# A change to a kernel

A Trainium2 kernel in Tile. Each change is traced through the code before it is run; then its result is given, and at the end why.

## The inputs

From the reference program:

~~~python
D_MODEL = 1024
BATCH = 1
SEQ = 1024
DEPTH = 1
CHUNK = 64
N_LEFT_CHUNKS = 8
HEAD_DIM = 64
N_HEADS_A = 8
N_HEADS_B = 8
WIDTH_A = N_HEADS_A * HEAD_DIM
WIDTH_B = N_HEADS_B * HEAD_DIM
MIX_WIDTH = WIDTH_A + WIDTH_B
MAX_REL = 128
Q_BLOCK = 128
D_FF = 2816
CONV_WIDTH = 3
EPS = 1e-6
NEG_INF = -1e30
kernel_name = "hybrid_chunked_stickbreaking_convffn"
_drawn_inputs = setup_inputs
def setup_inputs(seed: int = 0) -> dict:
    key = jax.random.key(seed)
    ks = jax.random.split(key, 16)
    f32 = jnp.float32
    x = jax.random.normal(ks[0], (BATCH, SEQ, D_MODEL), f32)
    norm1_g = 1.0 + 0.02 * jax.random.normal(ks[1], (DEPTH, D_MODEL), f32)
    w_in = jax.random.normal(ks[2], (DEPTH, D_MODEL, 3 * MIX_WIDTH), f32) * D_MODEL ** -0.5
    rel_bias = 0.1 * jax.random.normal(ks[3], (DEPTH, N_HEADS_A, 2 * MAX_REL + 1), f32)
    norm_a_g = 1.0 + 0.02 * jax.random.normal(ks[4], (DEPTH, WIDTH_A), f32)
    norm_b_g = 1.0 + 0.02 * jax.random.normal(ks[5], (DEPTH, WIDTH_B), f32)
    w_out = jax.random.normal(ks[6], (DEPTH, MIX_WIDTH, D_MODEL), f32) * MIX_WIDTH ** -0.5
    norm2_g = 1.0 + 0.02 * jax.random.normal(ks[7], (DEPTH, D_MODEL), f32)
    w_ffn_in = jax.random.normal(ks[8], (DEPTH, D_MODEL, 2 * D_FF), f32) * D_MODEL ** -0.5
    conv_w = jax.random.normal(ks[9], (DEPTH, CONV_WIDTH, 2 * D_FF), f32) * CONV_WIDTH ** -0.5
    conv_b = 0.01 * jax.random.normal(ks[10], (DEPTH, 2 * D_FF), f32)
    w_ffn_out = jax.random.normal(ks[11], (DEPTH, D_FF, D_MODEL), f32) * D_FF ** -0.5
    final_g = 1.0 + 0.02 * jax.random.normal(ks[12], (D_MODEL,), f32)
    return {"x": x, "norm1_g": norm1_g, "w_in": w_in, "rel_bias": rel_bias,
            "norm_a_g": norm_a_g, "norm_b_g": norm_b_g, "w_out": w_out,
            "norm2_g": norm2_g, "w_ffn_in": w_ffn_in, "conv_w": conv_w,
            "conv_b": conv_b, "w_ffn_out": w_ffn_out, "final_g": final_g}
def setup_inputs(seed=0):
    import zlib
    import numpy as np
    out = dict(_drawn_inputs(seed))
    spreads = {}
    factors = {'norm_a_g': 5.319, 'norm_b_g': 5.129, 'norm2_g': 5.023, 'conv_b': 8.0, 'final_g': 2.887}
    for name, (base, spread) in spreads.items():
        noise = np.random.default_rng([zlib.crc32(name.encode()), seed]).standard_normal(out[name].shape)
        drawn = base * np.exp(spread * noise) if base else spread * noise
        out[name] = __import__('jax').numpy.asarray(drawn.astype(out[name].dtype))
    for name, factor in factors.items():
        out[name] = (out[name] * factor).astype(out[name].dtype)
    return out
~~~

## The kernel

This version passes the check below. Parts that the changes do not touch are left out, as marked.

~~~python
from contextlib import ExitStack, contextmanager
import concourse.bass as bass
import concourse.tile as tile
from concourse import mybir
from concourse._compat import with_exitstack
from concourse.masks import make_identity
F32 = mybir.dt.float32
F32R = mybir.dt.float32r
BF16 = mybir.dt.bfloat16
AF = mybir.ActivationFunctionType
ALU = mybir.AluOpType
AX = mybir.AxisListType
P = 128
T = 1024
D = 1024
KT = 8
G = 2
GW = 512
FF = 2816
NF = FF // P
EPS = 1e-6
# ... lines 22 to 28 stand in the diff
POOLD = (2, 6)
POOLM = (2,)
RATE_B, LEAD_B = 32.0, 8.0
RATES_A, LEAD_A = (27.0, 27.0, 27.5, 28.5), 4.0
DRAIN = 1.6
PAUSE = 0.66
LATE = 3
SQ_LAG = 2
WARM = 10
TAIL_A = (6, 8, 4)
X2_TAGS = ("x0", "x1", "x2", "x3", "x4", "x5", "h0", "l0")
H2_TAGS = {0: ("x6", "x7")}
C_G1, C_G2, C_GY, C_GF, C_W0, C_W1, C_W2, C_CB, C_TB = 0, 8, 16, 24, 32, 76, 120, 164, 208
# ... lines 42 to 45 left out
def tile_hybrid_block(
# ... lines 47 to 54 left out
    w_up: bass.AP,
    w_dn: bass.AP,
    outT: bass.AP,
):
    nc = tc.nc
    V, S, PE, GP = nc.vector, nc.scalar, nc.tensor, nc.gpsimd
    cp = ctx.enter_context(tc.tile_pool(name="cp", bufs=1))
    wp = ctx.enter_context(tc.tile_pool(name="wp", bufs=2))
    ps = ctx.enter_context(tc.tile_pool(name="ps", bufs=2, space=bass.MemoryType.PSUM))
    dp = ctx.enter_context(tc.tile_pool(name="dp", bufs=1, space=bass.MemoryType.DRAM))
    pools = {}
    @contextmanager
    def stage(name):
        with tc.tile_pool(
            name=f"{name}p", bufs=2, space=bass.MemoryType.PSUM, reuse_waits="tile"
        ) as pools["psum"]:
            with tc.tile_pool(name=f"{name}s", bufs=2, reuse_waits="tile") as pools["sbuf"]:
                yield
    def big(name):
        return pools["psum"].tile([P, 2 * GW], F32, tag="big", name=name)
    def zbank(name):
        return pools["psum"].tile([P, GW], F32, tag="z", name=name, bufs=4)
    def med(name):
        return ps.tile([P, GW], F32, tag="med", name=name)
    def pj(name):
        return ps.tile([P, GW], F32, tag="pj", name=name)
# ... lines 81 to 84 left out
    def c1(off):
        return cst[:, off : off + 1]
# ... lines 87 to 119 left out
    def sub(out, a, b, eng=None):
        (eng or V).tensor_tensor(out=out, in0=a, in1=r32(b), op=ALU.subtract)
    def split(hi, lo, src, eng=None):
        S.copy(hi, src)
        sub(lo, src, hi, eng)
    def weights(src, name, pool=wp, tags=("wh", "wl"), eng=None, raw=None, lo_eng=None, bufs=None):
        if raw is None:
            raw = wp.tile([P, D], F32, tag="wr", name=f"{name}_r", bufs=1)
        if src is not None:
            (eng or nc.sync).dma_start(raw, src)
        hi = pool.tile([P, D], F32R, tag=tags[0], name=f"{name}_h", bufs=bufs)
        lo = pool.tile([P, D], F32R, tag=tags[1], name=f"{name}_l", bufs=bufs)
        split(hi, lo, raw, lo_eng)
        return hi, lo
    def rows(g):
        return slice(g * GW, (g + 1) * GW)
    def mm3(outs, wh, wl, sl, mh, ml, first, last, groups=(0, 1)):
        for i, (w, t) in enumerate(((wh, mh), (wh, ml), (wl, mh))):
            for o, g in zip(outs, groups):
                PE.matmul(
                    o, w[:, sl], t[:, rows(g)],
                    start=first and i == 0, stop=last and i == 2,
                )
    def cols(k):
        return slice(k * P, (k + 1) * P)
    def root(r, sums, width):
        S.activation(r, sums, AF.Sqrt, bias=eps, scale=1.0 / width)
        V.reciprocal(r, r)
    def totals(sums, nc_, name):
        o = med(f"{name}_ms")
        for n, s in enumerate(sums):
            for c in range(nc_):
                PE.matmul(
                    o[:, 2 * c : 2 * c + 2], s[:, cols(c)], ones[:, :2],
# ... lines 154 to 156 left out
    def rstd(sums, c0, c1, width, rn, name):
        root(rn[:, c0:c1], totals(sums, c1 - c0, name), width)
    def across(ob, rn, c0, c1):
        for c in range(c0, c1):
            PE.transpose(ob[:, cols(c - c0)], rn[:, c : c + 1].to_broadcast([P, P]), ident)
    def spread(rn, c0, c1, rb, name):
        ob = med(f"{name}_rb")[:, : (c1 - c0) * P]
        across(ob, rn, c0, c1)
        S.copy(rb, ob)
# ... lines 166 to 168 left out
    rn1 = one("rn1", "rn1", shape=(P, 8))
    rn2 = one("rn2", "rn2", shape=(P, 8))
    rn3 = one("rn3", "rn3", shape=(P, 8))
    with tc.tile_pool(name="kp", bufs=2) as kp:
        rb1 = kp.tile([P, T], F32, tag="rb", name="rb1", bufs=1)
        def work(tag, name, dt=F32):
            return pools["sbuf"].tile([P, 2 * GW], dt, tag=tag, name=name)
        def half_work(tag, name, dt=F32, bufs=4):
            return pools["sbuf"].tile([P, GW], dt, tag=tag, name=name, bufs=bufs)
        def slot(k, name, dt=F32):
            return one(f"x{k}", name, dt, pool=cp if k < 8 else kp) if k < 8 else kp.tile(
                [P, T], dt, tag=f"x{k}", name=name, bufs=1
            )
        pe_order = tc.manual_schedule(engines={PE.engine})
        pe_order.__enter__()
        start = stage("start")
        start.__enter__()
        zero = kp.tile([P, 2 * GW], BF16, tag="tmp", name="zero")
        V.memset(zero, 0.0)
        warm = pj("warm")
        for _ in range(WARM):
            PE.matmul(warm, zero[:, :P], zero[:, :GW], start=True, stop=True)
        def preload(src, name, tag, pool=wp, tags=("wh", "wl"), bufs=None):
            return weights(src, name, pool, tags, raw=work(tag, f"{name}_r"), bufs=bufs)
        halves = (slice(0, GW), slice(GW, T))
        raw = work("wa", "q0_r")
        pre = {12: (wp.tile([P, D], F32R, tag="wh", name="q0_h"), wp.tile([P, D], F32R, tag="wl", name="q0_l"))}
        t0 = slot(0, "xin0")
        nc.sync.dma_start(raw[:, halves[0]], w_in[12][:, halves[0]])
        nc.sync.dma_start(t0[:, halves[0]], xT[0][:, halves[0]])
# ... lines 199 to 237 left out
        V.tensor_tensor(out=sums[0], in0=sums[0], in1=sums[1], op=ALU.add)
        pre[0] = preload(w_v[0], "v0_0", "wa", kp, ("y1", "y2"), 1)
        pre[1] = preload(w_v[1], "v0_1", "wb", kp, ("x10", "x11"), 1)
        def project(ct, outs, name):
            wh, wl = weights(w_in[ct], name, lo_eng=GP)
# ... lines 243 to 287 left out
        def project_qk(n):
            base, p = (12, n) if n < 4 else (0, n - 4)
            for ct, what, stack in ((base + p, "q", stack_q), (base + 4 + p, "k", stack_k)):
                outs = [pj(f"{what}{n}_p{g}") for g in range(G)]
                wh, wl = weights(w_in[ct], f"{what}{n}", lo_eng=GP)
# ... lines 293 to 297 left out
                for i, (g, k) in enumerate(steps):
# ... lines 299 to 301 left out
                    last = count[g] == KT
# ... lines 303 to 307 left out
        def project_v(n):
# ... lines 309 to 312 left out
            for half_t in range(2):
                os = [pj(f"v{n}_p{half_t}_{i}") for i in range(2)]
# ... lines 315 to 335 left out
        class BlockB:
# ... lines 337 to 342 left out
            def scores(self):
                qa, qb, ka, kb, la, lb = qk_of[self.n]
                d, c0, w, nm = self.d, self.c0, self.w, self.nm
# ... lines 346 to 373 left out
            def suffix(self):
                j, nm, c0, w = self.j, self.nm, self.c0, self.w
# ... lines 376 to 394 left out
                    self.e = kp.tile([P, GW], F32, tag="eb", name=f"e{nm}")
                    S.activation(self.e[:, :w], tt[:, c0:], AF.Exp, scale=-1.0)
            def output(self):
                j, nm, c0, w = self.j, self.nm, self.c0, self.w
# ... lines 399 to 414 left out
            bias = kp.tile([P, 2, 2 * P], F32, tag="eb", name=f"bias{p}")
# ... lines 416 to 423 left out
        class BlockA:
# ... lines 425 to 430 left out
            def scores(self, h):
# ... lines 432 to 434 left out
                bias, qs, nm = bias_of[p], cols(i), f"a{p}_{i}_{h}"
# ... lines 436 to 457 left out
                pr = pools["sbuf"].tile([P, 5 * P], F32, tag="ws", name=f"p{nm}", bufs=3)
# ... lines 459 to 468 left out
            def turn(self, h):
                nk, nm = self.nk, f"a{self.p}_{self.i}"
                m = min(nk, 4)
                if h == 0:
                    self.pt = pools["sbuf"].tile([P, 10, P], F32, tag="pt", name=f"pt{nm}")
# ... lines 474 to 511 left out
        x2, yh, yl, yb_of, yq_of, bias_of = {}, {}, {}, {}, {}, {}
# ... lines 513 to 545 left out
        def out_b(dps, before_g1=()):
            for dp in dps:
                wh, wl = weights(w_out[dp], f"wob{dp}")
# ... lines 549 to 573 left out
        tc.keep_in_program_order(S.preload_act_table_set("natural_log_exp_and_others"))
        for st, o in ((stack_q, oq), (stack_k, ok)):
            for _ in st(0, [o[:, rows(g)] for g in range(G)]):
                pass
            next(v0)
        start.__exit__(None, None, None)
        at = {"qk": -1, "av": -1}
        def filler():
            yield from v0
            for n in range(1, 8):
                if n % 2 == 0:
                    while at["av"] < n - 3:
                        yield None
                    yield from project_v(n)
                while at["qk"] < n - 2:
                    yield None
                yield from project_qk(n)
            while at["qk"] < 6:
                yield None
            yield from out_b(range(LATE), prepare_b(rbb_of[0], 1))
            while at["qk"] < 7:
                yield None
            yield from out_b(range(LATE, 4))
        fill = filler()
        done = [0.0]
        def run(amount):
            done[0] -= amount
            while done[0] < 0:
                c = next(fill, None)
                if c is None:
# ... lines 604 to 606 left out
        def need(n):
            def missing():
                return len(qk_of.get(n, ())) < 6 or n not in v_of
            while missing():
                c = next(fill)
                if c is not None:
# ... lines 613 to 616 left out
        x2_d = [dp.tile([P, T], F32, tag=f"x2{d}", name=f"x2d{d}") for d in range(KT)]
        with stage("b"):
            blocks = [
                BlockB(n, g, j) for n in range(4) for g in range(G) for j in range(4 * g + 4)
            ]
            run(LEAD_B)
            for b in range(len(blocks) + 2):
                cur = blocks[b] if b < len(blocks) else None
                step = (cur.cost * RATE_B if cur else DRAIN) / 3
                if cur:
                    if cur.g == 0 and cur.j == 0:
                        need(cur.n)
                        yb_of[cur.n] = kp.tile([P, T], F32, tag=f"y{(0, 1, 2, 1)[cur.n]}", name=f"y{cur.n}", bufs=1)
                        at["qk"] = cur.n - 1
                    cur.scores()
                    if b == len(blocks) - 1:
                        at["qk"] = 3
# ... lines 634 to 637 left out
                if 0 <= b - 2 < len(blocks):
                    o = blocks[b - 2]
                    o.output()
                    if o.g == 1 and o.j == 7:
                        n, y = o.n, yb_of[o.n]
                        at["av"] = n
                        nc.sync.dma_start(spill[n], y)
                        for g in range(G):
                            S.activation(y[:, rows(g)], y[:, rows(g)], AF.Square)
# ... lines 647 to 650 left out
        a_stage.__enter__()
        blocks = [BlockA(p, i) for p in range(4) for i in range(KT)]
# ... lines 653 to 657 left out
        for b in range(len(blocks) + 2):
# ... lines 659 to 662 left out
            if b == len(blocks):
                at["qk"] = 7
            if cur and cur.i == 0:
                n, p = cur.n, cur.p
                at["qk"] = n - 1
                need(n)
            if b in (2, 3):
                g = b - 2
                V.tensor_copy(
                    rn2[:, 4 * g : 4 * g + 4], totals([yb_of[0][:, rows(g)]], 4, f"nb_{g}")
# ... lines 673 to 680 left out
            if cur and cur.p == 3 and cur.i in (3, 4):
                g = cur.i - 3
                V.tensor_copy(
                    rn3[:, 4 * g : 4 * g + 4], totals([sq_of[0][:, rows(g)]], 4, f"na_{g}")
# ... lines 685 to 687 left out
            for h in range(2):
# ... lines 689 to 691 left out
                if ending and h == 0:
                    ending.output()
                    if ending.i == 7:
                        at["av"] = ending.n
                    if ending.i % 4 == 3:
                        p, r = ending.p, rows(ending.i // 4)
                        yq = yq_of[p]
                        if p == 0:
                            if ending.i == 3:
                                sq_of[0] = kp.tile([P, T], F32, tag="y3", name="sq_a", bufs=1)
                            S.activation(sq_of[0][:, r], yq, AF.Square)
                        else:
                            S.activation(yq, yq, AF.Square)
# ... lines 705 to 711 left out
        for _ in range(TAIL_A[0]):
            next(fill, None)
        add_last(1)
        root(rn3, rn3, 512)
        rba = kp.tile([P, T], F32, tag="rb", name="rba", bufs=1)
        for _ in range(TAIL_A[1]):
            next(fill, None)
        for g in range(G):
            for _ in range(TAIL_A[2]):
                next(fill, None)
            spread(rn3, 4 * g, 4 * g + 4, rba[:, rows(g)], f"na_{g}")
        for _ in fill:
            pass
        def norm_part(d, r, accs, pool, name):
            x2_part(x2, d, r, accs, pool, name)
        def x2_part(x2, d, r, accs, pool, name, sq=None):
            own = KT - len(accs)
            if d == 0 or d > own:
                S.activation(accs[max(d - own, 0)], x2[d][:, r], AF.Square)
            else:
                if sq is None:
                    sq = pool.tile([P, GW], F32, tag="sq", name=f"{name}_sq{d}", bufs=1)
                sq = sq[:, : r.stop - r.start]
                S.activation(sq, x2[d][:, r], AF.Square)
                GP.tensor_tensor(out=accs[0], in0=accs[0], in1=sq, op=ALU.add)
        wa = [
            weights(w_out[4 + dp], f"woa{dp}", pool, (hi, lo), bufs=bufs)
            for dp, (pool, hi, lo, bufs) in enumerate((
                (wp, "wh", "wl", None), (wp, "wh", "wl", None),
                (kp, "x8", "x9", 1), (kp, "x10", "x11", 1),
            ))
        ]
# ... lines 744 to 770 stand in the diff
                nc.sync.dma_start(x2_d[d][:, rows(g)], x2[d][:, rows(g)])
# ... lines 772 to 781 stand in the diff
        lo, hi = halves
        def at(slot, name, dt=F32):
            pool = wp if slot == "wr" else fp if slot[0] == "s" else cp
            return pool.tile([P, T], dt, tag=slot, name=name, bufs=1)
        def minus(out, a, b, eng):
# ... lines 787 to 793 stand in the diff
        def conv(ct, o, t):
            S.activation(t, o, AF.Identity, bias=c1(C_CB + ct), scale=c1(C_W2 + ct))
            for lag, c in ((1, C_W1), (2, C_W0)):
                V.scalar_tensor_tensor(
                    out=t[:, lag:], in0=o[:, : T - lag], scalar=c1(c + ct),
                    in1=t[:, lag:], op0=ALU.mult, op1=ALU.add,
                )
        act_d = [dp.tile([P, T], F32, tag=f"a{f}", name=f"act{f}") for f in range(NF)]
        t3, tb, up_p, up_raw = [None] * 4, [None] * 4, {}, {}
        scratch = [at(f"s{12 + i}", f"scr{i}") for i in range(2)]
        RAWS = (("wr", "x3"), ("s4", "s5"))
        def load_up(f):
            up_raw[f] = [at(t, f"up{ct}_r") for t, ct in zip(RAWS[f % 2], (f, NF + f))]
            for t, ct in zip(up_raw[f], (f, NF + f)):
                nc.sync.dma_start(t, w_up[ct])
        def prepare_up(f):
            g, v = up_raw.pop(f)
            wh, wl = [wp.tile([P, D], F32R, tag=t, name=f"up{f}{t}") for t in ("wh", "wl")]
            split(wh, wl, g, V)
# ... lines 813 to 841 stand in the diff
            pair, r = {
                "b11": (hp2[k], lo), "t1": (hp2[k], hi), "b21": (hp2[k + 4], lo),
                "b22": (hp2[k + 4], hi), "t4": (tb[k], lo), "t2": (tb[k], hi),
            }[what]
            return pair[0][:, r], pair[1][:, r]
        def product(o, f, left, what, start=True):
            wh, wl = up_p[f].pop(left)
            for k in range(4):
                bh, bl = right(what, k)
                for i, (w, t) in enumerate(((wh, bh), (wh, bl), (wl, bh))):
                    PE.matmul(
                        o, w[:, cols(k)], t, start=start and k == 0 and i == 0,
                        stop=k == 3 and i == 2, skip_group_check=True,
                    )
        def finish(f, cg, cv):
            gt, vt = at("s9", f"gt{f}"), at(("s10", "l0")[f % 2], f"vt{f}")
            conv(f, cg, gt)
            conv(NF + f, cv, vt)
# ... lines 860 to 918 stand in the diff
            cg, cv = at("s7", f"cg{f}"), at("s8", f"cv{f}")
            r = halves[f % 2]
            u2, u3 = scratch[0][:, r], scratch[1][:, r]
            a, e = zbank(f"u{f}_a"), zbank(f"u{f}_e")
            p1 = fp.tile([P, GW], F32, tag="eb", name=f"p1_{f}", bufs=1)
            product(a, f, "a11", "b11")
            S.copy(p1, a)
            after(0)
            b = med(f"u{f}_b")
# ... lines 928 to 942 stand in the diff
            plus(cv[:, lo], u3, d, V)
            after(5)
            product(e, f, "s4", "b22", False)
            plus(cg[:, hi], u2, e, V)
            finish(f, cg, cv)
            after(6)
        dn_raw, where, n_piece, halves_of = {}, {}, [0], {}
        def load_down(p, what, slot):
            f = 2 * p + what // 2
            t = at(slot, f"dr{p}_{what}")
            nc.sync.dma_start(t, act_d[f] if what % 2 else w_dn[f])
            dn_raw[p, what], where[p, what] = t, slot
        def cut(src, name, eng):
            n = n_piece[0] % (RING + 4)
            n_piece[0] += 1
            if n < RING:
                return piece(src, name, eng)
            if (n - RING) % 2 == 0:
                halves_of[0] = [wp.tile([P, D], F32R, tag=t, name=f"{name}{t}") for t in ("wh", "wl")]
            h, l = [t[:, halves[(n - RING) % 2]] for t in halves_of[0]]
            split(h, l, src, eng)
            return h, l
        def prepare_down(entry):
            i, p = entry
            w0, x0 = dn_raw[p, 0], dn_raw[p, 1]
            w1, x1 = (dn_raw[p, 2], dn_raw[p, 3]) if i else (None, None)
            a, b, nm = None, None, f"{p}_{i}"
            if i == 0:
# ... lines 971 to 987 stand in the diff
                minus(b, b, x0[:, lo], V)
            else:
                a, b = w1[:, hi], x1[:, lo]
# ... lines 991 to 997 stand in the diff
            n = len(bank)
# ... lines 999 to 1015 stand in the diff
        def step_down(n=1):
            for _ in range(n):
                if "now" not in steps:
                    e = next(ready, None)
                    if e is None:
                        return
                    steps["now"], steps["entry"] = prepare_down(e), e
                    steps["half"] = 0
                next(steps["now"])
                steps["half"] += 1
# ... lines 1026 to 1031 stand in the diff
            if p < 5:
                free = {5: (1, 0), 6: (3, 2)}.get(i, ())
                if i == 6 and p:
                    return
                for n in free:
                    if waiting:
                        load_down(*waiting.pop(0), where[p, n])
# ... lines 1039 to 1045 stand in the diff
            for n, f in enumerate((2 * NP, 2 * NP + 1)):
                last_raw[f] = [at(where[1 + n, k], f"lr{f}_{k}") for k in (2, 3)]
# ... lines 1048 to 1054 stand in the diff
            ]
            res = [
                at(where[7, i], f"res{i}").rearrange("p (d t) -> p d t", d=4) for i in range(2)
            ]
            sqs = [at(where[8, i], f"n3_sq{i}") for i in range(2)]
            def final(c0, c_end):
                sl = slice(c0 * P, c_end * P)
                rstd([a[:, sl] for a in accs], c0, c_end, D, rn2, f"n3_{c0}")
                yield
                n = (c_end - c0) * P
                ob = zbank(f"n3_{c0}_rb")[:, :n]
                across(ob, rn2, c0, c_end)
                rb = fp.tile([P, GW], F32, tag="eb", name=f"n3_{c0}_rbs", bufs=1)[:, :n]
                S.copy(rb, ob)
                pool_d = POOLD if c_end == KT else POOLM
                for d in sorted(range(KT), key=lambda d: d not in pool_d):
                    x = x2[d][:, sl]
                    y = res[d // 4][:, d % 4, :] if c_end == KT else x
                    if d in pool_d:
                        GP.tensor_tensor(out=y, in0=x, in1=rb, op=ALU.mult)
                    else:
                        V.scalar_tensor_tensor(
                            out=y, in0=x, scalar=c1(C_GF + d), in1=ob, op0=ALU.mult, op1=ALU.mult
                        )
                    if c_end < KT:
                        nc.sync.dma_start(outT[d][:, sl], y)
                    if d not in pool_d:
                        yield
            def go(steps):
                for _ in range(steps):
                    while todo and next(todo[0], 1):
                        todo.pop(0)
            todo = []
            for c0, c_end in LAST:
                sl = slice(c0 * P, c_end * P)
                for d in range(KT):
                    o = (med if d % 2 else pj)(f"dnl_{d}_{c0}")[:, : (c_end - c0) * P]
                    for n, f in enumerate(chunk):
                        (wh, wl), (xh, xl) = last_w[f], last_x[f]
                        for i, (w, t) in enumerate(((wh, xh), (wh, xl), (wl, xh))):
                            PE.matmul(
                                o, w[:, cols(d)], t[:, sl], start=n == 0 and i == 0,
                                stop=n == len(chunk) - 1 and i == 2,
                            )
                    V.tensor_tensor(out=x2[d][:, sl], in0=x2[d][:, sl], in1=o, op=ALU.add)
                    x2_part(x2, d, sl, [a[:, sl] for a in accs], None, f"n3_{c0}", sqs[d % 2][:, :GW])
                    if d in (POOLD if c_end == KT else POOLM):
                        S.activation(x2[d][:, sl], x2[d][:, sl], AF.Copy, scale=c1(C_GF + d))
                    if d > 0:
                        go(2 if d == KT - 1 else 1)
                todo.append(final(c0, c_end))
# ... lines 1106 to 1115 stand in the diff
                nxt = prepare_up(f + 1)
                def after(n, nxt=nxt):
                    if n in (0, 1, 3, 4):
                        next(nxt)
            else:
                for n, slot in enumerate(("wr", "x3", "s4", "s5")):
                    load_down(0, n, slot)
                def after(n):
                    if n == 0:
                        step_down(2)
                    if n == 3:
                        for p, slots in ((1, ("s0", "s3")), (2, ("s11", "s6"))):
                            for k in range(2):
                                load_down(p, k, slots[k])
                    if n == 4:
                        for p, slots in ((3, ("x6", "x7")), (4, ("h1", "l1"))):
                            for k in range(2):
                                load_down(p, k, slots[k])
                        for p, slot in zip(range(1, 5), ("h2", "l2", "h3", "l3")):
                            load_down(p, 2, slot)
                        step_down(2)
                    if n == 5:
                        for p, slot in zip(range(1, 5), ("s1", "s2", "x0", "x4")):
                            load_down(p, 3, slot)
                        step_down(2)
            up_pair(f, after)
        u2n += [at(f"s{12 + i}", f"u2_{i}") for i in range(2)]
        for d, slot in enumerate(("h4", "l4", "h5", "l5", "h6", "l6", "h7", "l7")):
            x2n[d] = at(slot, f"x2n{d}")
# ... lines 1145 to 1150 stand in the diff
                if i == 2:
                    bank[c, i] = bank[c, 0]
                elif i in (3, 6):
                    bank[c, i] = bank[c, i - 2]
                else:
                    bank[c, i] = banks((i in (0, 2, 4)) == (c == 0))
                if (c, i) == (0, 2):
                    waiting += [(q, k) for q in range(5, 10) for k in (0, 1)]
                    for pair in early:
                        for slot in pair:
                            load_down(*waiting.pop(0), slot)
                    waiting += [(q, 2) for q in range(5, 10)] + [(q, 3) for q in range(5, 10)]
                if (c, i) == (1, 0):
                    load_last()
            o = bank[c, i]
            (xh, xl), (wh, wl) = dn_p.pop((i, p))
            for m in range(4):
                for j, (w, t) in enumerate(((wh, xh), (wh, xl), (wl, xh))):
                    PE.matmul(
                        o[m], w[:, cols(m)], t,
# ... lines 1171 to 1184 stand in the diff
def _layout(inputs):
    import numpy as np
    def a(name):
        return np.asarray(inputs[name])
    def cols(v):
        return v.reshape(-1, P).T
    def tiles(w):
        k, n = w.shape
        return w.reshape(k // P, P, n // P, P).transpose(2, 1, 0, 3).reshape(n // P, P, k)
    w_in = a("w_in")[0]
    w_v = np.concatenate([w_in[:, 2560:3072], w_in[:, 1024:1536]], axis=1)
    w_out = a("w_out")[0].reshape(2, 4, P, 4, 2 * P)[::-1].transpose(0, 3, 2, 1, 4).reshape(8, P, D)
    w_v = w_v.reshape(2, 4, P, 4, 2 * P).transpose(3, 0, 2, 1, 4).reshape(8, P, D)
# ... lines 1198 to 1200 left out
    consts = np.concatenate(
        [
            cols(a("norm1_g")[0]), cols(a("norm2_g")[0]), cols(a("norm_a_g")[0]),
            cols(a("norm_b_g")[0]), cols(a("final_g")), cols(conv_w[0]), cols(conv_w[1]),
            cols(conv_w[2]), cols(a("conv_b")[0]), np.broadcast_to(rel[:, -1], (P, 8)),
# ... lines 1206 to 1208 left out
    return {
        "xT": a("x")[0].T.reshape(KT, P, T),
# ... lines 1211 to 1215 left out
        "w_up": tiles(a("w_ffn_in")[0]),
        "w_dn": a("w_ffn_out")[0].reshape(NF, P, D),
    }
def kernel(**inputs):
# ... lines 1220 to 1224 left out
    for name, v in _layout(inputs).items():
        v = _np.ascontiguousarray(v)
        arrays[f"in_{name}_dram"] = v
        args.append(
            nc.dram_tensor(f"in_{name}_dram", v.shape, mybir.dt.from_np(v.dtype), kind="ExternalInput").ap()
        )
    out = nc.dram_tensor("out_0_dram", (KT, P, T), F32, kind="ExternalOutput").ap()
# ... lines 1232 to 1234 left out
    return _np.ascontiguousarray(r.results[0]["out_0_dram"].reshape(D, T).T)[None]
~~~

## The check

Each version is built for the chip and then run in the instruction-level simulator with its race detector on. The run must end, and the outputs must be finite and agree with the reference within bounds. A version can fail by a data race, a semaphore race, a deadlock, NaN or inf, wrong values, a read of memory that it has not written, or a refusal by the build. The simulator fills memory that was never written with NaN and refuses most reads of bytes that still belong to an earlier tile. Tile gives a tile its slot at its first write; tiles of one tag take their slots in the order in which the code first writes them, while other ready work may be reordered; a deadlock over slots is found when the kernel is built. The race detector takes semaphore waits and drains, with what follows from them, as order. Queue order serves between TensorE's matmuls and transposes, except in the row-tile case below; on another engine it does not order a compute instruction's write after an earlier compute instruction's read, whatever the distance. It also counts as data races, when nothing orders them, two engines on one PSUM bank and 32-partition quadrant, reads included; two matmuls from different row tiles of one tiling mode into one bank and quadrant; and two Pool instructions in which different Q7 cores both read or both write the same 16 partitions, the cores being counted from each operand's start partition. A wait on an engine's compute instruction covers its earlier compute instructions. Most reads of SBUF or PSUM bytes last written under another tensor's name are refused, padding included.

## Change 1, to the kernel above

~~~diff
--- before.py
+++ after.py
@@ -22,7 +22,8 @@
 NEG = -1e30
 EMAX = float(2.0 ** 60)
 K_ORDER = (tuple(range(8)), (0, 4, 1, 5, 2, 6, 3, 7))
-RING, AHEAD = 7, 4
+RING = 7
+POOL_I = (0, 3, 6)
 T_SLOTS = (("s0", "s1", "s2"), ("s3", "x0", "x4"), ("s11", "x1", "x5"), ("s6", "x2", "h0"))
 CHUNKS = (range(5), range(5, 10))
 LAST = ((0, 3), (3, 6), (6, 8))
@@ -744,27 +745,34 @@
         acc0 = kp.tile([P, 2 * GW], F32, tag="v", name="n2_acc0", bufs=4)
         accs = {0: [acc0[:, rows(i)] for i in range(2)]}
         hp2 = [None] * KT
-        def second_norm(g, pool):
+        def second_norm(g):
             r = rows(g)
-            rb2 = pool().tile([P, GW], F32, tag="eb", name=f"rb2_{g}", bufs=(2, 1)[g])
             rstd(accs[g], 4 * g, 4 * g + 4, D, rn1, f"n2_{g}")
             yield
-            spread(rn1, 4 * g, 4 * g + 4, rb2, f"n2_{g}")
-            for i, k in enumerate(K_ORDER[g]):
+            ob = med(f"n2_{g}_rb")
+            across(ob, rn1, 4 * g, 4 * g + 4)
+            for k in K_ORDER[g]:
                 if g == 0:
                     hp2[k] = hpair(k, "h2", H2_TAGS.get(k))
                 f = x2[k][:, r]
                 V.scalar_tensor_tensor(
-                    out=f, in0=f, scalar=c1(C_G2 + k), in1=rb2, op0=ALU.mult, op1=ALU.mult
+                    out=f, in0=f, scalar=c1(C_G2 + k), in1=ob, op0=ALU.mult, op1=ALU.mult
                 )
-                split(hp2[k][0][:, r], hp2[k][1][:, r], f, GP if g == 0 or i % 2 else V)
+                split(hp2[k][0][:, r], hp2[k][1][:, r], f)
                 yield
-        norms = [second_norm(0, lambda: kp), second_norm(1, lambda: pools["sbuf"])]
+        own_order = tc.manual_schedule(engines={V.engine, S.engine, GP.engine})
+        norms = [second_norm(g) for g in range(G)]
         up_w = {}
+        def first_weights(ct):
+            up_w[ct] = weights(None, f"up{ct}", raw=up_r[ct])
+        up_r = {ct: kp.tile([P, D], F32, tag="v", name=f"up{ct}_r", bufs=4) for ct in (0, NF)}
+        for ct in (0, NF):
+            nc.sync.dma_start(up_r[ct], w_up[ct])
         for g in range(G):
             if g == 1:
                 at1 = wp.tile([P, 2 * GW], F32, tag="wr", name="n2_at1", bufs=1)
                 accs[1] = [at1[:, rows(i)] for i in range(2)]
+                own_order.__enter__()
             for d in range(KT):
                 for _ in out_part(*wa[d // 2], 0, d, g, "pa"):
                     pass
@@ -772,10 +780,8 @@
                 norm_part(d, rows(g), accs[g], kp, f"n2_{g}")
                 for _ in range((0, (1, 1, 1, 1, 1, 1, 1, 2)[d])[g]):
                     next(norms[0])
-        for ct in (0, NF):
-            raw = kp.tile([P, D], F32, tag="v", name=f"up{ct}_r", bufs=4)
-            up_w[ct] = weights(w_up[ct], f"up{ct}", raw=raw)
-        fh, fl = [a for a, _ in hp2], [b for _, b in hp2]
+                if g == 1 and d in (4, 6):
+                    first_weights((0, NF)[d // 2 - 2])
         a_stage.__exit__(None, None, None)
     with stage("ffn"):
         fp = pools["sbuf"]
@@ -787,7 +793,7 @@
             eng.tensor_tensor(out=out, in0=a, in1=b, op=ALU.subtract)
         def plus(out, a, b, eng):
             eng.tensor_tensor(out=out, in0=a, in1=b, op=ALU.add)
-        def piece(src, name, eng):
+        def piece(src, name, eng=None):
             h, l = [fp.tile([P, GW], F32R, tag=t, name=f"{name}{t}", bufs=RING) for t in ("ph", "pl")]
             split(h, l, src, eng)
             return h, l
@@ -813,29 +819,38 @@
             p = up_p[f] = {"a11": (wh[:, lo], wl[:, lo]), "a12": (wh[:, hi], wl[:, hi])}
             plus(v[:, lo], v[:, lo], v[:, hi], GP)
             minus(g[:, lo], v[:, lo], g[:, lo], GP)
-            p["s2"] = piece(g[:, lo], f"us2_{f}", GP)
+            if f > 2:
+                p["s2"] = piece(g[:, lo], f"us2_{f}", GP)
             minus(g[:, hi], g[:, hi], g[:, lo], V)
+            if f == 2:
+                p["s4"] = piece(g[:, hi], f"us4_{f}")
+                p["s2"] = piece(g[:, lo], f"us2_{f}")
+                yield
             minus(g[:, lo], v[:, hi], g[:, lo], V)
             p["s3"] = piece(g[:, lo], f"us3_{f}", GP)
-            yield
+            if f > 2:
+                yield
             p["s1"] = piece(v[:, lo], f"us1_{f}", GP)
-            yield
+            if f > 2:
+                yield
             p["a22"] = piece(v[:, hi], f"ua22_{f}", GP)
             yield
-            p["s4"] = piece(g[:, hi], f"us4_{f}", GP)
-            yield
+            if f > 2:
+                p["s4"] = piece(g[:, hi], f"us4_{f}", GP)
+                yield
+        def raw_t1(k):
+            return scratch[k // 2][:, halves[k % 2]]
         def combine(k):
-            a, b = x2[k], x2[k + 4]
-            minus(a[:, lo], a[:, hi], a[:, lo], V)
-            minus(a[:, hi], b[:, hi], a[:, hi], GP)
-            minus(b[:, hi], b[:, hi], a[:, lo], V)
+            a, b, t1 = x2[k], x2[k + 4], raw_t1(k)
+            minus(t1, a[:, hi], a[:, lo], V)
+            minus(a[:, hi], b[:, hi], a[:, hi], V)
+            minus(b[:, hi], b[:, hi], t1, V)
             minus(b[:, lo], b[:, lo], b[:, hi], V)
             s0, s1, s2 = T_SLOTS[k]
             t3[k] = at(s0, f"t3_{k}", F32R)
             tb[k] = [at(s, f"tb_{k}_{s}", F32R) for s in (s1, s2)]
-            split(*tb[k], b, V if k % 2 else GP)
-            split(t3[k][:, lo], t3[k][:, hi], a[:, hi], GP)
-            split(hp2[k][0][:, hi], hp2[k][1][:, hi], a[:, lo], V)
+            split(t3[k][:, lo], t3[k][:, hi], a[:, hi])
+            split(*tb[k], b)
         def right(what, k):
             if what == "t3":
                 return t3[k][:, lo], t3[k][:, hi]
@@ -860,59 +875,87 @@
             S.activation(gt, gt, AF.Silu)
             V.tensor_tensor(out=vt, in0=vt, in1=gt, op=ALU.mult)
             nc.sync.dma_start(act_d[f], vt)
-        def up_first(between):
+        def up_first():
             o = {(g, ct): zbank(f"u{ct}_{g}") for g in range(G) for ct in (0, NF)}
-            cg, cv = at("s7", "cg0"), at("s8", "cv0")
+            c = {f: (at("s7", f"cg{f}"), at("s8", f"cv{f}")) for f in (0,)}
             load_up(1)
-            nxt = prepare_up(1)
-            for g in range(G):
-                for n, ct in enumerate((0, NF)):
-                    wh, wl = up_w[ct]
-                    for i, k in enumerate(K_ORDER[g]):
-                        if g == 0:
-                            between(8 * n + i)
-                        mm3(
-                            [o[g, ct]], wh, wl, cols(k), hp2[k][0], hp2[k][1],
-                            i == 0, i == KT - 1, (g,),
-                        )
-                for ct, c in ((0, cg), (NF, cv)):
-                    S.copy(c[:, rows(g)], o[g, ct])
+            raws = up_raw.pop(1)
+            w1 = [[], []]
+            def weights1(n):
+                w1[n] += [piece(raws[n][:, r], f"up1_{n}{i}") for i, r in enumerate(halves)]
+            def plain(o, w, k, g, first, last, r=None):
+                wh, wl = w
+                for i, (a, t) in enumerate(((wh, 0), (wh, 1), (wl, 0))):
+                    PE.matmul(
+                        o, a[:, cols(k if r is None else r)], hp2[k][t][:, rows(g)],
+                        start=first and i == 0, stop=last and i == 2,
+                    )
+            n = 0
+            for ct in (0, NF):
+                for k in range(KT):
+                    if n == 4:
+                        next(norms[1])
+                        weights1(0)
+                    if 7 <= n <= 14:
+                        next(norms[1])
+                    plain(o[0, ct], up_w[ct], k, 0, k == 0, k == KT - 1)
+                    n += 1
+                S.copy(c[0][ct // NF][:, lo], o[0, ct])
+            for i, k in enumerate(K_ORDER[1]):
+                for ct in (0, NF):
+                    plain(o[1, ct], up_w[ct], k, 1, i == 0, i == KT - 1)
+            weights1(1)
+            combine(0)
+            for ct in (0, NF):
+                S.copy(c[0][ct // NF][:, hi], o[1, ct])
+            for k in (1, 2, 3):
+                combine(k)
+            load_up(2)
+            nxt = prepare_up(2)
             next(nxt)
+            finish(0, *c[0])
+            c[1] = (at("s7", "cg1"), at("s8", "cv1"))
+            for n, bank in enumerate((med, pj)):
+                os = [bank(f"u1_{n}{g}") for g in range(G)]
+                for k in range(KT):
+                    for g in range(G):
+                        plain(os[g], w1[n][k // 4], k, g, k == 0, k == KT - 1, k % 4)
+                for g in range(G):
+                    S.copy(c[1][n][:, rows(g)], os[g])
+                if n == 0:
+                    next(nxt)
             for k in range(4):
-                combine(k)
-                if k < 3:
-                    next(nxt)
-            load_up(2)
-            finish(0, cg, cv)
-        def up_second(nxt):
-            f = 1
-            cg, cv = at("s7", f"cg{f}"), at("s8", f"cv{f}")
-            u2, u3 = scratch[0][:, hi], scratch[1][:, hi]
-            u4 = scratch[1][:, lo]
-            a, a2, x = (zbank(f"u1_{n}") for n in ("a", "a2", "x"))
-            p1 = fp.tile([P, GW], F32, tag="eb", name="p1_1", bufs=1)
+                split(hp2[k][0][:, hi], hp2[k][1][:, hi], raw_t1(k))
+            return c[1]
+        def up_second(nxt, before):
+            f = 2
+            a, a2, x = (zbank(f"u2_{n}") for n in ("a", "a2", "x"))
+            p1 = fp.tile([P, GW], F32, tag="eb", name="p1_2", bufs=1)
             product(a, f, "a11", "b11")
             S.copy(p1, a)
-            next(nxt)
             product(a2, f, "a12", "b21")
+            product(x, f, "s4", "b22")
+            u2, u3, u4 = scratch[0][:, lo], scratch[1][:, lo], scratch[1][:, hi]
+            finish(1, *before)
+            cg, cv = at("s7", f"cg{f}"), at("s8", f"cv{f}")
             plus(cg[:, lo], p1, a2, V)
-            product(x, f, "s4", "b22")
-            b = med("u1_b")
+            b = med("u2_b")
             product(b, f, "s2", "t2")
             plus(u2, p1, b, V)
             next(nxt)
-            c = pj("u1_c")
+            c = pj("u2_c")
             product(c, f, "s3", "t3")
             plus(u3, u2, c, V)
             next(nxt)
-            e = zbank("u1_e")
+            e = zbank("u2_e")
             product(e, f, "s1", "t1")
             plus(cv[:, hi], u3, e, V)
             plus(u4, u2, e, V)
             next(nxt)
-            d = pj("u1_d")
+            d = pj("u2_d")
             product(d, f, "a22", "t4")
             plus(cv[:, lo], u3, d, V)
+            next(nxt)
             plus(cg[:, hi], u4, x, V)
             finish(f, cg, cv)
         def up_pair(f, after):
@@ -928,15 +971,15 @@
             product(b, f, "s2", "t2")
             plus(u2, p1, b, V)
             after(1)
-            product(a, f, "a12", "b21", False)
-            S.copy(cg[:, lo], a)
-            after(2)
             c = pj(f"u{f}_c")
             product(c, f, "s3", "t3")
             plus(u3, u2, c, V)
-            after(3)
+            after(2)
             product(e, f, "s1", "t1")
             plus(cv[:, hi], u3, e, V)
+            after(3)
+            product(a, f, "a12", "b21", False)
+            S.copy(cg[:, lo], a)
             after(4)
             d = pj(f"u{f}_d")
             product(d, f, "a22", "t4")
@@ -971,17 +1014,17 @@
                 a, b = w0[:, lo], x0[:, lo]
             elif i == 1:
                 a, b = w0[:, hi], x0[:, lo]
-                plus(a, a, w1[:, hi], GP)
+                plus(a, a, w1[:, hi], V)
                 minus(b, x0[:, hi], b, V)
             elif i == 2:
                 a, b = w1[:, lo], x1[:, lo]
-                minus(w0[:, lo], w0[:, hi], w0[:, lo], GP)
+                minus(w0[:, lo], w0[:, hi], w0[:, lo], V)
             elif i == 3:
                 a, b = w1[:, lo], x1[:, hi]
-                minus(a, a, w0[:, lo], GP)
+                minus(a, a, w0[:, lo], V)
             elif i == 4:
                 a, b = w0[:, hi], x0[:, hi]
-                minus(a, w1[:, hi], w0[:, lo], GP)
+                minus(a, w1[:, hi], w0[:, lo], V)
                 minus(b, x1[:, hi], b, V)
             elif i == 5:
                 a, b = w0[:, lo], x1[:, hi]
@@ -991,7 +1034,7 @@
                 minus(b, b, x1[:, hi], V)
             dn_p[entry] = [cut(b, f"dx{nm}", V)]
             yield
-            dn_p[entry].append(cut(a, f"dw{nm}", GP))
+            dn_p[entry].append(cut(a, f"dw{nm}", GP if i in POOL_I else V))
             yield
         dn_p, x2n, u2n, bank = {}, [None] * KT, [], {}
         def banks(which):
@@ -999,17 +1042,19 @@
             if which:
                 return [med(f"dm{n}_{i}") for i in range(2)] + [pj(f"dj{n}_{i}") for i in range(2)]
             return [zbank(f"dz{n}_{i}") for i in range(4)]
-        def collect(c, i, o):
-            for m in range(4):
-                if i in (0, 5):
-                    u = u2n[m // 2][:, halves[m % 2]]
-                    if (c, i) == (0, 0):
-                        S.copy(u, o[m])
-                    else:
-                        plus(u, u, o[m], V)
+        def collect(c, i, o, m):
+            if i in (0, 5):
+                u = u2n[m // 2][:, halves[m % 2]]
+                if (c, i) == (0, 0):
+                    S.copy(u, o[m])
                 else:
-                    x, r = {1: (4, hi), 2: (0, lo), 3: (0, hi), 4: (4, hi), 6: (4, lo)}[i]
-                    plus(x2n[x + m][:, r], x2n[x + m][:, r], o[m], V)
+                    plus(u, u, o[m], V)
+            else:
+                x, r = {1: (4, hi), 2: (0, lo), 3: (0, hi), 4: (4, hi), 6: (4, lo)}[i]
+                plus(x2n[x + m][:, r], x2n[x + m][:, r], o[m], V)
+        def spread_u2(d, r, m):
+            u = u2n[m // 2][:, halves[m % 2]]
+            plus(x2n[d + m][:, r], x2n[d + m][:, r], u, V)
         entries = [(c, i, p) for c, ps_ in enumerate(CHUNKS) for i in range(7) for p in ps_]
         ready = iter([(i, p) for _, i, p in entries])
         steps = {}
@@ -1026,6 +1071,7 @@
                 if steps["half"] == 2:
                     del steps["now"]
                     freed(*steps["entry"])
+        late = []
         early = [("x1", "x5"), ("x2", "h0"), ("s7", "s8"), ("s9", "s10")]
         waiting = []
         def freed(i, p):
@@ -1039,7 +1085,7 @@
             elif i == 5 and p in (5, 6):
                 f = 2 * NP + p - 5
                 last_x[f] = [at(where[p, n], f"lx{f}_{n}", F32R) for n in (1, 0)]
-                split(*last_x[f], last_raw[f][1], GP)
+                late.append(lambda f=f: split(*last_x[f], last_raw[f][1]))
         NP = 10
         last_w, last_x, last_raw = {}, {}, {}
         def load_last():
@@ -1048,7 +1094,7 @@
                 for t, src in zip(last_raw[f], (w_dn[f], act_d[f])):
                     nc.sync.dma_start(t, src)
                 last_w[f] = [at(where[3 + n, k], f"lw{f}_{k}", F32R) for k in (2, 3)]
-                split(*last_w[f], last_raw[f][0], GP)
+                late.append(lambda f=f: split(*last_w[f], last_raw[f][0]))
         def last_down(chunk, x2):
             accs = [
                 at(where[1 + i // 2, 2 + i % 2], f"n3_acc{i}") for i in range(4)
@@ -1106,10 +1152,12 @@
             go(20)
             for i in range(2):
                 nc.sync.dma_start(outT[4 * i : 4 * i + 4, :, sl].rearrange("d p t -> p d t"), res[i])
-        up_first(lambda k: next(norms[1]) if k == 4 or 7 <= k <= 14 else None)
-        nxt = prepare_up(2)
-        up_second(nxt)
-        for f in range(2, NF):
+        before = up_first()
+        load_up(3)
+        nxt = prepare_up(3)
+        up_second(nxt, before)
+        own_order.__exit__(None, None, None)
+        for f in range(3, NF):
             load = f + 1 < NF
             if load:
                 load_up(f + 1)
@@ -1145,6 +1193,8 @@
         step_down(2)
         for d in (4, 5, 6, 7, 0, 1, 2, 3):
             nc.sync.dma_start(x2n[d], x2_d[d])
+        down_order = tc.manual_schedule(engines={V.engine, S.engine, GP.engine})
+        down_order.__enter__()
         for n, (c, i, p) in enumerate(entries):
             ps_ = CHUNKS[c]
             if p == ps_[0]:
@@ -1171,14 +1221,20 @@
                         start=i in (0, 1, 4, 5) and p == ps_[0] and j == 0,
                         stop=p == ps_[-1] and j == 2, skip_group_check=True,
                     )
+            for _ in range(1 if n < len(entries) - 5 else 5):
+                if late:
+                    late.pop(0)()
             step_down(2)
             if p == ps_[-1]:
-                collect(c, i, o)
+                late += [lambda c=c, i=i, o=o, m=m: collect(c, i, o, m) for m in range(4)]
                 if (c, i) == (1, 5):
-                    for d, r in ((4, lo), (0, hi), (4, hi)):
-                        for m in range(4):
-                            u = u2n[m // 2][:, halves[m % 2]]
-                            plus(x2n[d + m][:, r], x2n[d + m][:, r], u, GP if m % 2 else V)
+                    late += [
+                        lambda d=d, r=r, m=m: spread_u2(d, r, m)
+                        for m in range(4) for d, r in ((0, hi), (4, lo), (4, hi))
+                    ]
+        for do in late:
+            do()
+        down_order.__exit__(None, None, None)
         with tc.manual_schedule(engines={V.engine, GP.engine}):
             last_down([2 * NP, 2 * NP + 1], x2n)
     pe_order.__exit__(None, None, None)
~~~

### Trace

1. Hunks in order.
- Constants: `AHEAD` goes, `POOL_I` comes.
- `second_norm`: `rb2` (tag eb) goes; V reads PSUM tile `ob` (tag med) directly; splits go to V.
- `own_order` fixes V, S and GP order from g == 1. `up_r` (kp tag v) is loaded early; `first_weights` runs at d = 4 and 6.
- `prepare_up`: f == 2 gets its own yields. `combine` keeps t1 in `scratch`.
- `up_first` does f = 0 and 1 plainly with ring pieces `w1`; `up_second` does f = 2. `up_pair` moves its a12 product later.
- Down: cuts and sums move between GP and V; `collect`, the `last_*` splits and `spread_u2` go through `late`, under `down_order`.

2. Generator counts. `norms[0]` has 1 + 8 yields and the g == 1 loop calls it 1·7 + 2 = 9 times. `norms[1]` is called at n = 4 and n = 7..14, also 9. `prepare_up(2)` has two yields (after s2, after a22) and gets two calls: one after `load_up(2)`, one at `if n == 0`. `prepare_up(3)` yields after s3, s1, a22 and s4; `up_second` calls it four times. `after` calls on (0, 1, 3, 4), four. No generator runs dry and no piece is left out.

3. Is the f == 2 arithmetic still right? g lo = s2, then g hi = A12 − s2 = s4. s4 and s2 are split before `minus(g[:, lo], v[:, hi], g[:, lo], V)` overwrites s2 with s3. All keys that `up_second` pops exist.

4. With V, S and GP in program order, does any tile wait on a later reader? Ring of 7: w1 takes pieces 0–3, f = 2 takes s4, s2, s3 as 4–6, then s1 and a22 need the slots of `w1[0]`. The second `next(nxt)` stands after the n = 0 matmuls that read `w1[0]`. For f = 3, s2 and s3 reuse `w1[1]`, read at n = 1; s1, a22, s4 reuse f = 2's s4, s2, s3, whose products precede the calls. In `up_pair`, f + 1's s1 at `after(1)` takes the slot of f's s2, read by product b just before; a22 at `after(3)` takes s3's, read by c; s4 at `after(4)` takes s1's, read by e. No wait points forward.

5. wh/wl, two slots. At g = 1, d = 4 `wa[0]` was last read at d = 1; at d = 6 `wa[1]` at d = 3. `prepare_up(2)` reuses `up_w[0]` after the g = 1 matmuls, and `prepare_up(3)` reuses `up_w[NF]`. The raws `up_r` are in kp, and `first_weights` reads them before kp closes.

6. x2 slots. tb[1] takes x0 and x4, that is x2[0] and x2[4], dead after `combine(0)`. tb[2] takes x1, x5, dead after `combine(1)`; tb[3] takes x2, h0, dead after `combine(2)`. `load_up(2)` takes x3 after `combine(3)`. Does `vt1` in l0 (x2[7]) come too early? `finish(1)` runs in `up_second`, after `split(*tb[k], b)` for k = 3. s4/s5 are reloaded by `load_up(3)` after both `weights1` calls.

7. t1. Half hi of hp2[k], k < 4, must hold the plain rows until f = 1 is done. `split(hp2[k][0][:, hi], hp2[k][1][:, hi], raw_t1(k))` stands after both f = 1 matmul loops. The four `raw_t1` halves are distinct: s12 lo, s12 hi, s13 lo, s13 hi. u2, u3, u4 overwrite them only after those splits. cg2 in s7 is first written after `finish(1, *before)` has read cg1; the source places `at("s7", ...)` after it.

8. PSUM before the down stage. `up_first`: four z tiles, plus med for the totals and for `ob`; then `u1_0*` in two med and `u1_1*` in two pj, after `ob`'s last reader. `up_second`: a, a2, x, e are four z, each after an S.copy of the old one. `ob` is one PSUM input beside SBUF `f`; the Trainium skill (PSUM) allows VectorE one PSUM tensor input. During g = 1, `ob` holds one med slot over eight calls. `out_part`'s bank is in lines left out; one half-width output a call would leave the other med slot, but that is not shown.

9. Where `hpair` meets live yh/yl slots under the new fixed order is also left out; the printed tags (h1–h7, l1–l7, x6, x7) show no later reader.

10. `up_pair` reorder. a12 still accumulates onto bank a after `S.copy(p1, a)`, with start False; e is another bank. In the last trip (f = 21) loads into s0, s3, s11, s6 at n == 3 follow the t3 product; x6, x7, h1.. at n == 4 follow t1; s1, s2, x0, x4 at n == 5 follow t4. All come after the last readers.

11. `late` against bank reuse: bank[c, 2] is bank[c, 0] with accumulation, so could a late collect pick up the second sum? c = 0: four collects are queued at the end of i = 0 and popped in i = 1, p = 0..3, before i = 2. For c = 1, `load_last` adds two splits at n = 35 behind four collects; n = 35..39 pop the four and one split, leaving one split. (1,0)'s collects then follow it: n = 40..44 pop exactly five, and (1,2) starts at n = 45. Just in time.

12. The `freed` splits: entry n prepares n + 4, so (1,5,5), index 60, is prepared at n = 56 and index 61 at n = 57. Queue after n = 54: four collects. n = 55..58 pop them, n = 59 pops one split. Then one split and (1,4)'s four collects take n = 60..64; (1,6) on that bank starts at n = 65. Again exactly in time. The queue at n = 64 gets 4 + 12 items, and n = 65..69 pop up to 25. `for do in late` empties the last four before `last_down`.

13. Do delayed splits read overwritten raws? `last_raw` is in slots of p = 1, 2, which `n3_acc` takes only in `last_down`, after the queue is empty. last_x slots (w0, x0 of p = 5, 6) are dead after i = 5: the printed i = 6 branch reads w1 and x1. Lambdas bind f, c, i, o, m by default arguments, so no late binding. `spread_u2` follows (1,5)'s collects, so u2 is complete; its sums with (4, lo) commute with i = 6's.

14. Down ring: 11 pieces a cycle, at most eight live (three entries ahead and the one being cut), so a reused slot is at least five entries old. V waits for PE only on earlier entries, and PE on collects already popped.

15. Weighing. Riskiest new access is the matmul of (1,2) and (1,6) onto a bank whose collects sit in `late`; steps 11 and 12 show `late.pop(0)()` drains them one entry earlier. The remaining doubt is a slot deadlock from the fixed order around `out_part` and `hpair`, whose lines are left out. No printed line gives a fault, so a pass is forecast.

Verdict before the run: it passes the check (chance of passing: 80 in 100).

### Result

The version deadlocked.

~~~text
DeadlockException: Deadlock detected!
Tile up24_r_7010 (needed by I-7012, InstDMACopy from kernel.py::814) is waiting for a slot of tag 'x3' of pool 'cp' (bufs=1); all of that tag's slots are held by x2_3_5922.
Tile n2_acc0_6382 (needed by I-6406, InstActivation from kernel.py::731) is waiting for a slot of tag 'v' of pool 'kp' (bufs=4); all of that tag's slots are held by up0_r_6385, up22_r_6386, yl2_5387, yl3_5968.
If the tiles on a line above must be live at the same time, raise bufs= for their tag or give some of them another tag.
  line 1288, in kernel: with tile.TileContext(nc, schedule_with_timeline_sim=True) as tc:
~~~

## Trying a fix

Tag `v` of `kp` has four slots. The second message line shows `yl2` and `yl3` in two of them, so only two are left for three new tiles: `up0_r`, `up22_r` and `n2_acc0`. The change put the DMAs into `up_r` before the g loop. Their first writes therefore precede the first write of `n2_acc0`, the Square in `x2_part`, although its `tile()` call comes first. The weight tiles are not released before `first_weights` at g = 1, and `yl2`, `yl3` are likely read by `out_part` until g = 1 ends. The totals of g = 0 need `n2_acc0` before that. `up24_r` waiting on `x2_3` is downstream. A repair can let `n2_acc0` be written first. Issuing both loads on entering g = 1 still precedes their reads; the g = 0 totals free a slot for `up22_r`.

~~~diff
--- before.py
+++ after.py
@@ -767,6 +767,4 @@
             up_w[ct] = weights(None, f"up{ct}", raw=up_r[ct])
         up_r = {ct: kp.tile([P, D], F32, tag="v", name=f"up{ct}_r", bufs=4) for ct in (0, NF)}
-        for ct in (0, NF):
-            nc.sync.dma_start(up_r[ct], w_up[ct])
         for g in range(G):
             if g == 1:
@@ -774,4 +772,6 @@
                 accs[1] = [at1[:, rows(i)] for i in range(2)]
                 own_order.__enter__()
+                for ct in (0, NF):
+                    nc.sync.dma_start(up_r[ct], w_up[ct])
             for d in range(KT):
                 for _ in out_part(*wa[d // 2], 0, d, g, "pa"):
~~~

`n2_acc0` and `up0_r` take the two free slots. `up22_r` waits for the g = 0 totals, issued at g = 1, d = 0, and is read only at d = 6, so nothing waits forward. No tile or byte is added. The new risk is small; a second fault hidden behind this one, in the fixed order around the left-out `out_part` and `hpair` or in the down stage, weighs more. A pass is the likelier outcome. Chance of passing: 77 in 100.

The patched version passed the check.

The run confirms that `n2_acc0` now gets its slot and that no further fault was hidden; the patched version was not run on a chip. The patch cures the slot order: `n2_acc0` is first written before either load. The try's "nothing waits forward" is too strong: the load of `up22_r` waits for the g = 0 totals, which stand later in the code. That wait is harmless because neither the totals nor what they need waits for `up22_r`, and DMAs on `nc.sync` are outside `own_order`. That `out_part` reads `yl2` and `yl3` until g = 1 ends is the try's guess at left-out lines. Both loads could likely also stand just after the first `norm_part` call of g = 0.

## Why change 1 failed

A tile takes its slot at its first write, not at `tile(...)`, and first writes within one tag keep the code's order; the stated behaviour of Tile gives this rule. Before the change both raws were created and loaded after the whole `for g in range(G)` loop, so the accumulator was written first, and its readers and the `out_part` products were already issued.

On a chip. The build stops while the instructions are being ordered, so no program exists and nothing reaches a chip.

The trace in hindsight. Step 5 is true as far as it goes but stopped short: "The raws `up_r` are in kp, and `first_weights` reads them before kp closes." It tested the lifetime of the pool and never the four slots of tag `v`, though step 1 had noted the early load on that tag. Listing that tag's tiles by first write, beside the printed `acc0 = kp.tile([P, 2 * GW], F32, tag="v", name="n2_acc0", bufs=4)`, would have put the two loads ahead of it.

Step 4's "No wait points forward" holds for the ring, but the step had asked about any tile and looked at no other tag there. Step 15's "No printed line gives a fault" cannot be called false from the printed code alone: it puts three tiles on the four slots of tag `v`, and the lines that place `yl2` and `yl3` there are left out. What the printed lines did show is that two hoisted loads now precede the first write of `acc0` on a shared tag, with its other tiles unseen. That was the place for the doubt, which the step put on the fixed order around `out_part` and `hpair`; its forecast of a pass was wrong.

Step 13 says "Lambdas bind f, c, i, o, m by default arguments"; the `late` lambdas also bind d and r, which is harmless.

To carry over. When a change hoists a load into a shared-tag tile, list every tile of that tag in order of first write, count them against `bufs`, and check that each one's release does not stand behind a first write that is still waiting for a slot.
